# A change to a kernel

A Trainium2 kernel in raw Bass. Each change is traced through the code before it is run; then its result is given, and at the end why.

## The inputs

From the reference program:

~~~python
D_MODEL = 1024
BATCH = 1
SEQ = 512
DEPTH = 4
N_MIXERS = 3
EPS = 1e-6
N_GLA = (DEPTH + 2) // 3
N_SGU = (DEPTH + 1) // 3
N_FOX = DEPTH // 3
GLA_HEADS = 4
GLA_DK = D_MODEL // (2 * GLA_HEADS)
GLA_DV = D_MODEL // GLA_HEADS
GLA_KD = GLA_HEADS * GLA_DK
GLA_VD = GLA_HEADS * GLA_DV
GLA_RANK = 16
GLA_NORMALIZER = 16.0
GLA_CHUNK = 64
GLA_IN = 2 * GLA_KD + 2 * GLA_VD + GLA_RANK
SGU_WIDTH = D_MODEL
SGU_GROUPS = 4
SGU_GDIM = SGU_WIDTH // SGU_GROUPS
SGU_CHUNK = 128
SGU_IN = 3 * SGU_WIDTH
FOX_HEADS = 16
FOX_DH = 64
FOX_AD = FOX_HEADS * FOX_DH
FOX_BLOCK = 128
FOX_IN = 4 * FOX_AD + FOX_HEADS
FORGET_BIAS_INIT = 2.0
DEPTH_2 = 2
N_MIXERS_2 = 2
NEG_INF = -1e30
MIX_WIDTH = D_MODEL
TOK_WIDTH = 3 * MIX_WIDTH // 4
MEM_WIDTH = MIX_WIDTH // 4
DILATED_GROUPS = ((128, 1), (512, 4), (2048, 16))
ATT_HEAD_DIM = 64
ATT_HEADS = TOK_WIDTH // ATT_HEAD_DIM
HEADS_PER_GROUP = ATT_HEADS // len(DILATED_GROUPS)
BAND_BLOCK = 64
REL_BUCKETS = 32
REL_MAX_DIST = 1024
def setup_inputs(seed=0):
    out = dict(first_inputs(seed))
    for name, value in second_inputs(seed + 1).items():
        if name != "x":
            out[name + "_2"] = value
    return out
def setup_inputs(seed=0):
    import zlib
    import numpy as np
    out = dict(_drawn_inputs(seed))
    spreads = {}
    factors = {'fox_b_f': 75.176, 'dn_out_norm_2': 19.72, 'fox_g_q': 3.718, 'fox_g_k': 3.915}
    for name, (base, spread) in spreads.items():
        noise = np.random.default_rng([zlib.crc32(name.encode()), seed]).standard_normal(out[name].shape)
        drawn = base * np.exp(spread * noise) if base else spread * noise
        out[name] = jnp.asarray(drawn.astype(out[name].dtype))
    for name, factor in factors.items():
        out[name] = (out[name] * factor).astype(out[name].dtype)
    return out
~~~

## The kernel

This version passes the check below. Parts that the changes do not touch are left out, as marked.

~~~python
from contextlib import ExitStack
import concourse.bass as bass
from concourse import mybir
F32 = mybir.dt.float32
F32R = mybir.dt.float32r
I8 = mybir.dt.int8
ALU = mybir.AluOpType
ACT = mybir.ActivationFunctionType
AX = mybir.AxisListType.X
P = 128
S = 512
TT = S // P
D = 1024
KT = D // P
BW = 512
CK = 2
NS = 6
# ... lines 18 to 20 left out
GH, GDK, GDV = 4, 128, 256
GRANK = 16
LEVELS = [1, 2, 4, 8, 16, 32, 64]
SG, SGD = 4, 256
FH, FD = 16, 64
AH, AHG = 12, 4
DILS = (1, 4, 16)
HALF = 64
NBUCKET, MAXDIST = 32, 1024
MH, MD, ML = 4, 64, 256
NH = 6
# ... lines 32 to 39 left out
def program(nc, io, out):
    ctx = ExitStack()
    with ctx:
        def sb(name, shape, dt=F32):
            return ctx.enter_context(nc.sbuf_tensor(name, shape, dt))
        def sem(name):
            return ctx.enter_context(nc.semaphore(name))
        def sig(prefix, names):
            return Group(**{n: sem(f"{prefix}_{n}") for n in names.split()})
        PS = ctx.enter_context(nc.psum_tensor("PS", [P, 8, 512], F32))
        x = sb("x", [P, TT, D])
        with nc.sbuf_tensor("hT_a", [P, KT, S], F32) as hT_a, nc.sbuf_tensor("hT_b", [P, KT, S], F32) as hT_b:
            pass
        hT_hi = sb("hT_hi", [P, KT, S], F32R)
        hT_lo = sb("hT_lo", [P, KT, S], F32R)
        with nc.sbuf_tensor("w_raw", [P, NS, CK, BW], F32) as w_raw:
# ... lines 56 to 68 left out
        stat = sb("stat", [P, 64])
        tmp = sb("tmp", [P, D])
        ajunk = sb("ajunk", [P, BW])
        hf = tmp[:].rearrange("p (a s) -> p a s", a=2)
# ... lines 73 to 76 left out
        w_lodone = sem("w_lodone")
        w_used = sem("w_used")
        ps_evac = sem("ps_evac")
# ... lines 80 to 85 left out
        def then_dve(ins):
            own["dve"] += 1
            ins.then_inc(dve_own, 1)
            nc.vector.wait_ge(dve_own, own["dve"])
        def then_act(ins):
            own["act"] += 1
            ins.then_inc(act_own, 1)
            nc.scalar.wait_ge(act_own, own["act"])
# ... lines 94 to 105 left out
        def add_block(w, pieces, halves=False):
            kt = w.shape[0] // P
            first = len(chunks)
# ... lines 109 to 117 left out
        def add_out(w):
            nk = w.shape[0] // (P * CK)
            wk = w.rearrange("(k p) n -> p k n", p=P)
            ob = Group(first=len(chunks), body=[], win=[[], []], nk=nk)
# ... lines 122 to 131 left out
        def bank_set(b):
            return 4 * b.half
# ... lines 134 to 147 left out
        def act_feed(upto):
            for n in range(fed.act, min(upto + 1, len(chunks))):
                m = width(n)
                nc.scalar.wait_ge(w_landed[n % NS], landed_at[n])
                if n >= NS:
                    nc.scalar.wait_ge(w_used, n - NS + 1)
                nc.scalar.activation(w_hi[:, n % NS, :, 0:m], w_raw[:, n % NS, :, 0:m], ACT.Copy).then_inc(w_hidone, 1)
            fed.act = max(fed.act, upto + 1)
        def dve_feed(upto):
            for n in range(fed.dve, min(upto + 1, len(chunks))):
                m = width(n)
                nc.vector.wait_ge(w_hidone, n + 1)
                nc.vector.tensor_tensor(w_lo[:, n % NS, :, 0:m], w_raw[:, n % NS, :, 0:m],
                                        w_hi[:, n % NS, :, 0:m].bitcast(F32), ALU.subtract).then_inc(w_lodone, 1)
            fed.dve = max(fed.dve, upto + 1)
        def ahead(b):
            return b.last + NS - 1
# ... lines 165 to 168 left out
        def form_pass(form, n, c, k, a_hi, a_lo, start, stop):
            if form[0] == "T":
                _, bank, at = form
                w = slice(at, at + P)
                return triple(PS[:, bank, 0:a_hi.shape[2]], w_hi[:, n % NS, k, w], w_lo[:, n % NS, k, w],
                              a_hi[:, CK * c + k, :], a_lo[:, CK * c + k, :], start, stop)
            _, bank, order, t, at, m = form
            w = slice(at, at + m)
            return triple(PS[:, bank, 0:m], order(a_hi[:, CK * c + k, :], t), order(a_lo[:, CK * c + k, :], t),
                          w_hi[:, n % NS, k, w], w_lo[:, n % NS, k, w], start, stop)
        def pe_block(b, forms, a_hi, a_lo, act_ready=None):
            if b.before:
                nc.tensor.wait_ge(ps_evac, b.before.ev)
            for c in range(b.n):
                n = b.first + c
                nc.tensor.wait_ge(w_lodone, n + 1)
                if act_ready:
                    nc.tensor.wait_ge(*act_ready[c])
                for form in forms:
                    for k in range(CK):
                        mm = form_pass(form, n, c, k, a_hi, a_lo, c == 0 and k == 0, c == b.n - 1 and k == CK - 1)
                mm.then_inc(w_used, 1)
        def T_forms(b):
            return [("T", bank_set(b) + j, j * P) for j in range(4)]
        def natural_tile(a, t):
            return a[:, t * P:(t + 1) * P]
        def tok_forms(b, m=BW, at=0):
            return [("tok", bank_set(b) + t, natural_tile, t, at, m) for t in range(TT)]
# ... lines 197 to 234 left out
        NVEC = sum(m for _, m in vec_src)
        def vcol(name, at=0, n=KT):
            return vcols[:, vec[name] + at:vec[name] + at + n]
        vec_landed = sem("vec_landed")
        x_landed = sem("x_landed")
        consts = sem("consts")
        vecT_done = sem("vecT_done")
        vcols_done = sem("vcols_done")
# ... lines 243 to 250 stand in the diff
            for k in range(KT // 2):
                nc.sync.dma_start(first_mod[k], w[:, 2 * k:2 * k + 2, 0:4 * BW]).then_inc(m0_landed[k], 16)
        def act_loads():
            at = 0
            for src, n in vec_src:
                nc.scalar.dma_start(vrows[at:at + n, :], src).then_inc(vec_landed, 16)
                at += n
            nc.scalar.dma_start(conv_rows, io["dn_conv_2"].rearrange("a c (r p) -> (a c r) p", p=P)).then_inc(vec_landed, 16)
            nc.scalar.dma_start(band.table[0:NBUCKET, :], io["rel_bias_2"]).then_inc(band_in, 16)
            nc.scalar.dma_start(band.tabs[:], io["rel_onehot"].rearrange("g r n -> r g n")).then_inc(band_in, 16)
        def pool_setup():
# ... lines 262 to 270 left out
            for l, s in enumerate(LEVELS):
# ... lines 272 to 274 left out
                for v, lo, hi in ((a, 0, s - 1), (c, s, 2 * s - 1)):
# ... lines 276 to 278 left out
                    last = pool.affine_select(out=v, in_=v, compare_op=ALU.is_ge, fill=0.0, base=hi,
# ... lines 280 to 296 left out
            nc.vector.tensor_copy(conv_cols, PS[:, 7, P:P + CONV * 3 * NH])
            nc.vector.tensor_copy(identr[:], ident[0:32, 0:32])
            nc.vector.tensor_copy(vcols[:, 0:NVEC], PS[:, 7, 0:NVEC]).then_inc(vcols_done, 1)
        conv_rows = ajunk[0:CONV * 3 * NH, 0:P]
        conv_cols = vrows[:, 0:CONV * 3 * NH]
        def act_setup():
            nc.scalar.wait_ge(vcols_done, 1)
            nc.scalar.activation(cond[:], vcol("c"), ACT.Silu).then_inc(cond_done, 1)
# ... lines 305 to 313 stand in the diff
        m0_used = sem("m0_used")
        m_used = sem("m_used")
        m_row = sem("m_row")
        mfin = sem("mfin")
        modc_done = sem("modc_done")
        G_done = sem("G_done")
        macc_zero = sem("macc_zero")
        NMC = MB * KT
        MS = 4
        first = ExitStack()
        mraw = first.enter_context(nc.sbuf_tensor("mraw", [P, MS, 1, BW], F32))
        macc = first.enter_context(nc.sbuf_tensor("macc", [P, 3 * D], F32))
        G = first.enter_context(nc.sbuf_tensor("G", [P, D], F32))
        def region(stack, **shapes):
            e = ExitStack()
            made = {n: e.enter_context(nc.sbuf_tensor(f"{stack}_{n}", v[0], v[1] if len(v) > 1 else F32))
                    for n, v in shapes.items()}
            e.close()
            return Group(**made)
        start = region("start", xn=([P, TT, D],), mod=([P, 4, 4 * BW],), pad=([P, 2, BW],), tabs=([NBUCKET + 1, 3, 512],),
                       rows=([AHG, 3, 512],), table=([NBUCKET + 1, AH],))
        band = start
# ... lines 336 to 373 left out
        def dve_mod(s, b):
            if b >= len(mod_columns(s)):
                return
            if b == 0:
                nc.vector.wait_ge(m_row, mod_rows(s))
            m = mod_columns(s)[b][1]
            acc = macc[:, m * BW:(m + 1) * BW]
            for k in range(KT):
                n = (s - 1) * NMC + b * KT + k
                nc.vector.wait_ge(p_landed[n % MS], 16 * (n // MS + 1))
                nc.vector.scalar_tensor_tensor(out=acc, in0=mraw[:, n % MS, 0, :], scalar=cond[:, k:k + 1], in1=acc,
                                               op0=ALU.mult, op1=ALU.add).then_inc(m_used, 1)
                nc.vector.wait_ge(m_used, n + 1)
# ... lines 387 to 400 left out
        def dve_modfin(s, banks):
            v = PS[:, banks[0], 0:4 * KT].rearrange("p (j e) -> p j e", e=2)[:, :, 0]
            nc.vector.wait_ge(mfin, s + 1)
            if s < DEPTH:
                nc.vector.tensor_copy(modc[:, s % 2, 1, :], v[:, 0:KT])
                nc.vector.scalar_tensor_tensor(out=modc[:, s % 2, 0, :], in0=v[:, KT:2 * KT], scalar=1.0,
                                               in1=vcol("pre", KT * s), op0=ALU.add, op1=ALU.mult).then_inc(modc_done, 1)
            if s >= 1:
                for j in range(2):
# ... lines 410 to 416 stand in the diff
            q.region_free = (trans.tr, TT * (m + 1))
# ... lines 418 to 426 stand in the diff
                    nc.scalar.wait_ge(q.pre.tr, q.tb + nt)
                if k >= 2:
                    nc.scalar.wait_ge(q.pre.split, q.kb + k - 1)
                nc.scalar.activation(hf[:, k % 2, 0:nt * P], PS[:, k, 0:nt * P], ACT.Identity, scale=scale[:, k:k + 1],
                                     bias=0.0).then_inc(q.pre.hf, 1)
        def pre_dve(q, a_hi, a_lo, src, nt):
            for t in range(nt):
                nc.vector.wait_ge(q.pre.sd, q.tb + t + 1)
                then_dve(nc.vector.reciprocal(q.st[:, 12 + t:13 + t], q.st[:, 8 + t:9 + t]))
                nc.vector.tensor_scalar(q.xn[:, t, :], src[:, t, :], q.st[:, 12 + t:13 + t], None, ALU.mult).then_inc(q.pre.xnd, 1)
# ... lines 437 to 449 left out
        def trans_pe(cur, nxt, L):
            t_ = nc.tensor
            n0 = TT * L
# ... lines 453 to 542 left out
                    turn(2)
                unit(0, 2, 4)
                if cur:
                    turn(3)
                unit(1, 2, 4)
                unit(2, 0, 4)
                unit(3, 0, 4)
        def trans_act(cur, nxt, L):
# ... lines 551 to 574 stand in the diff
                if n0 + t:
                    a.wait_ge(trans.sp, n0 + t)
                if t == 0 and nxt.modulated:
                    a.wait_ge(*nxt.modulated)
                for k in range(KT):
                    ins = a.activation(tmp[:, k * P:(k + 1) * P], PS[:, 2 * t + k // 4, (k % 4) * P:(k % 4 + 1) * P],
                                       ACT.Identity, scale=nxt.scale[:, k:k + 1],
                                       bias=nxt.bias[:, k:k + 1] if nxt.bias is not None else 0.0)
                ins.then_inc(trans.ev, 1)
            f = nxt.ins[0].first if nxt else None
            if not nxt:
# ... lines 586 to 611 left out
        def trans_dve(cur, nxt, L):
            v = nc.vector
            n0 = TT * L
            def post(t):
# ... lines 616 to 621 left out
                for h in range(2):
                    ins = v.scalar_tensor_tensor(out=y[:, h * BW:(h + 1) * BW], in0=PS[:, 2 * t + h, :],
# ... lines 624 to 631 left out
            def split(t):
# ... lines 633 to 656 left out
            normed(1)
            split(0)
            post(2)
            split(1)
            normed(2)
            post(3)
            dve_feed(f + 2)
            normed(3)
# ... lines 665 to 715 stand in the diff
                    mm.then_inc(q.ot, 1)
                for h, g in heads:
# ... lines 718 to 723 stand in the diff
                    for l in range(NE):
                        c = NE * g + l
                        if c >= 2:
                            pe_.wait_ge(q.cp, c - 1)
                        if l:
                            pe_.wait_ge(q.kq, c + 1)
                        for t in range(TT):
                            ts = slice(t * P, (t + 1) * P)
# ... lines 732 to 744 stand in the diff
                    mm.then_inc(q.kv, 1)
                    if g:
                        pe_.wait_ge(q.on, g)
                    pe_.wait_ge(q.cp, NE * (g + 1))
                    pe_.wait_ge(q.qx, g + 1)
                    for t in range(TT):
                        o = PS[:, 5 + t // 2, (t % 2) * GDV:(t % 2 + 1) * GDV]
                        mm = pe_.matmul(o, r.AT[:, t, :], r.v[:, t, h * GDV:(h + 1) * GDV], start=True, stop=t == 0)
                        if t:
                            pe_.wait_ge(q.s, 3 * g + t)
                            mm = pe_.matmul(o, r.QX[:, t * P:(t + 1) * P], r.St[:, t - 1, :], start=False, stop=True)
                    mm.then_inc(q.o, 1)
# ... lines 757 to 795 stand in the diff
                                a.wait_ge(q.kv, g)
                            a.activation(r.KXT[:].rearrange("p t s -> p (t s)"), PS[:, 2, :], ACT.Copy).then_inc(q.kxs, 1)
# ... lines 798 to 816 stand in the diff
                    for l in range(NE):
# ... lines 818 to 823 stand in the diff
                                            bt[:, :, P - 1:P].to_broadcast([P, TT, P]), bt, ALU.subtract).then_inc(q.e, 1)
                            continue
                        s = LEVELS[l - 1]
                        ev = e.rearrange("p (n z s) -> p n z s", z=2, s=s)
                        bv = b_(h).rearrange("p (n z s) -> p n z s", z=2, s=s)
                        ref = bv[:, :, 0, s - 1:s].to_broadcast([P, S // (2 * s), s])
                        p.tensor_tensor(ev[:, :, 1, :], bv[:, :, 1, :], ref, ALU.subtract)
                        p.tensor_tensor(ev[:, :, 0, :], ref, bv[:, :, 0, :], ALU.subtract).then_inc(q.e, 1)
# ... lines 832 to 845 stand in the diff
                    then_dve(v.tensor_tensor(b_(h), b_(h), z_[:, h, :], ALU.subtract))
                    for t in range(TT):
# ... lines 848 to 853 stand in the diff
                        v.wait_ge(q.ot, g)
                    then_dve(v.reciprocal(stat[:, 52:56], stat[:, 44:48]))
                    for t in range(TT):
                        ins = v.tensor_scalar(r.o[:, t, :], PS[:, 5 + t // 2, (t % 2) * GDV:(t % 2 + 1) * GDV],
                                              stat[:, 52 + t:53 + t], None, ALU.mult)
                    ins.then_inc(q.on, 1)
                def gate(h, g):
# ... lines 861 to 870 stand in the diff
                        v.wait_ge(*((q.pe_e, c + 1) if l else (q.dg, g + 1)))
                        mask = ident[:].bitcast(mybir.dt.int32) if l == 0 else lvl[:, l - 1, :]
                        if l == 0 and g:
                            v.wait_ge(q.o, g)
                        if c:
                            v.wait_ge(q.cp, c)
                        v.copy_predicated(r.AT[:], mask.unsqueeze(1).to_broadcast([P, TT, P]),
                                          PS[:, l % 2, :].rearrange("p (t s) -> p t s", t=TT)).then_inc(q.cp, 1)
                    for l in range(NE):
                        c = NE * g + l
                        e = r.E[:, c % 2, :]
                        v.wait_ge(q.ex, c + 1)
                        if l == 0:
                            v.tensor_tensor(e, e, r.kT[:, h, :], ALU.mult).then_inc(q.kq, 1)
                            continue
                        s = LEVELS[l - 1]
                        ev = e.rearrange("p (n z s) -> p n z s", z=2, s=s)
                        for z, a in ((0, r.kT), (1, r.qT)):
                            ins = v.tensor_tensor(ev[:, :, z, :], ev[:, :, z, :],
                                                  a[:, h, :].rearrange("p (n z s) -> p n z s", z=2, s=s)[:, :, z, :], ALU.mult)
                        ins.then_inc(q.kq, 1)
                        copy_level(l - 1)
# ... lines 893 to 898 stand in the diff
                            gate(h - 1, g - 1)
                    copy_level(NE - 1)
                    v.wait_ge(q.kv, g + 1)
                    for t in range(3):
                        kv = PS[:, 3 + t // 2, (t % 2) * GDV:(t % 2 + 1) * GDV]
                        if t == 0:
                            ins = v.tensor_copy(r.St[:, 0, :], kv)
                        else:
                            ins = v.scalar_tensor_tensor(out=r.St[:, t, :], in0=r.St[:, t - 1, :], scalar=r.dec[:, t:t + 1],
# ... lines 908 to 916 stand in the diff
            q.st = stat
            norm_front(q, i)
            r = region(f"sgu{j}", v=([P, TT, D],), usT=([P, KT, S],), zt=([P, TT, S],), g=([P, D],), b=([P, D],),
                       ws=([P, SG, P],), wsT=([P, SG, P],), bs=([1, SG * P],), bn=([P, TT, 2, 6],), mv=([P, TT, 2],),
                       rs=([P, TT],))
            q.xn = region(f"sgu{j}x", xn=([P, TT, D],)).xn
            wb = project(io["sgu_w_in"][j], [2 * BW, 3 * BW, 0, BW, 4 * BW, 5 * BW])
            ob = add_out(io["sgu_w_out"][j])
            q.ins, q.ob, q.halves, q.tok = wb, ob, False, tok_forms(wb[0])
            q.modulated, q.scale, q.bias = (modc_done, i + 1), modc[:, i % 2, 0, :], modc[:, i % 2, 1, :]
            q.a_hi, q.a_lo, q.out_ready = hT_hi, hT_lo, None
            q.grow, q.g_ready = G, (G_done, i + 1)
            def load():
                for n in range(wb[0].first, wb[-1].last + 1):
                    sp_chunk(n)
                    if n == wb[0].first + NS - 1:
                        sp = nc.sync
# ... lines 934 to 1059 left out
        def fox_layer(i, j):
# ... lines 1061 to 1065 left out
            r = region(f"fox{j}", qT=([P, KT, S],), kT=([P, KT, S],), v=([P, TT, D],), szT=([P, KT, S],),
                       F=([FH, S],), FR=([P, 2, S],), cm=([P, P],), sums=([P, 4 * FH],), gains=([P, 8],),
                       st=([P, 3, 4],))
# ... lines 1069 to 1078 left out
            kinds = (4, 0, 1, 2, 3, 5, 6, 7)
            wb = project(w, [c * BW for c in kinds])
            ob = add_out(io["fox_w_out"][j])
# ... lines 1082 to 1087 left out
            def load():
                sp = nc.sync
# ... lines 1090 to 1101 left out
            def pe():
# ... lines 1103 to 1119 left out
                def scores(u):
# ... lines 1121 to 1123 left out
                    rows = slice(FD * (h % 2), FD * (h % 2) + FD)
# ... lines 1125 to 1140 left out
                def values(u):
# ... lines 1142 to 1145 left out
                    rows = slice(FD * (h % 2), FD * (h % 2) + FD)
# ... lines 1147 to 1159 left out
            def act():
                a = nc.scalar
                for n, b in zip(kinds, wb):
                    act_feed(ahead(b))
                    a.wait_ge(w_used, b.last + 1)
                    src = PS[:, bank_set(b):bank_set(b) + 4, :]
# ... lines 1166 to 1215 left out
            def dve():
# ... lines 1217 to 1234 left out
                def scale(u):
# ... lines 1236 to 1247 left out
                for u, (h, t) in enumerate(units):
# ... lines 1249 to 1251 left out
                        v.wait_ge(q.FR, h + 1)
                    if u >= 3:
                        v.wait_ge(q.pt, u - 2)
                    v.tensor_tensor_reduce(out=pb(u)[:, 0:n], in0=PS[:, u % 3, 0:n], in1=r.FR[:, h % 2, 0:n], scale=-1.0,
                                           scalar=-NEG, op0=ALU.add, op1=ALU.min, accum_out=r.st[:, u % 3, 0:1]).then_inc(q.ttr, 1)
                    if u >= 1:
                        scale(u - 1)
                scale(len(units) - 1)
# ... lines 1260 to 1266 stand in the diff
            else:
                nc.gpsimd.wait_ge(x_done, TT * DEPTH)
            nc.gpsimd.dma_start(grow.row[:], bass.AP(src.tensor, src.offset, [[0, P], [1, D]])).then_inc(grow.landed, 16)
        def mem_norm(m, raw, xn):
            q = Group(pre=mem_x, tb=2 * m, kb=KT * m, xn=xn, st=stat, raw=raw)
            return q
        NAT = lambda a, t: a[:, t * P:(t + 1) * P]
        BY4 = lambda a, t: a.rearrange("p (n r) -> p r n", r=4)[:, t, :]
        ORDER = (NAT, BY4, BY4)
        STRIDE = (1, 4, 4)
        su = sig("su", "sc ttr ex scl pt pts pv po")
        def softmax_units(units, u0, s0, p0, buf):
            Pb, PT, st = buf.P, buf.PT, buf.st
# ... lines 1280 to 1314 left out
            def act(out_view):
# ... lines 1316 to 1321 left out
                def take(w):
                    a.wait_ge(su.pv, w.u + 1)
                    dst, src = out_view(w, PS[:, 5 + w.pair % 2, :])
                    a.activation(dst, src, ACT.Copy).then_inc(su.po, 1)
# ... lines 1326 to 1337 left out
            def dve():
                v = nc.vector
                def scale(w):
# ... lines 1341 to 1356 left out
        def memory_units(r):
            units = []
            for h in range(MH):
                rows = slice(MD * (h % 2), MD * (h % 2) + MD)
                for t in range(TT):
                    s = (h * TT + t) % 4
                    units.append(Group(
                        q=r.qm[rows, h // 2, t * P:(t + 1) * P], k=r.mk[rows, h // 2, :], n=ML, bias=r.zero[:], norm=True,
                        v=[r.mv[:, k, h * MD:(h + 1) * MD] for k in range(ML // P)], rows=rows, t=t, local_pair=h // 2,
                        first=h % 2 == 0 and t == 0, last=h % 2 == 1 and t == TT - 1, g=3,
# ... lines 1367 to 1369 left out
        def att_layer(l):
# ... lines 1371 to 1385 left out
            kv = add_block(io["mem_w_kv_2"][0], [(0, 0, BW)])
            ob = add_out(io["att_w_out_2"][0])
# ... lines 1388 to 1391 left out
            def load():
                sp = nc.sync
# ... lines 1394 to 1398 left out
            for h in range(AH):
                g, hh = h // AHG, h % AHG
                rows = slice(64 * (h % 2), 64 * (h % 2) + 64)
                for t in range(TT):
# ... lines 1403 to 1411 left out
                    units.append(Group(
                        q=ORDER[g](r.qk[rows, h // 2, :], t), k=k, n=len(tiles) * P, bias=bias, norm=False,
                        v=[r.v[:, kt, h * 64:(h + 1) * 64] for kt in tiles], rows=rows, t=t, local_pair=h // 2,
                        first=h % 2 == 0 and t == 0, last=h % 2 == 1 and t == TT - 1, g=g,
# ... lines 1416 to 1418 left out
            mem = softmax_units(mu, len(units), 0, AH // 2, Group(P=r.P, PT=r.PT, st=None))
# ... lines 1420 to 1426 left out
            def pe():
                t_ = nc.tensor
                for n, b in list(enumerate(wb))[1:]:
                    s = bank_set(b)
                    if n < 3:
                        forms = T_forms(b)
                    elif n < 6:
                        forms = [("tok", s + t, ORDER[n - 3], t, 0, 256) for t in range(TT)]
                    else:
                        forms = [("T", s + j, j * P) for j in range(2)]
# ... lines 1437 to 1459 left out
            def act():
# ... lines 1461 to 1468 left out
                for n, b in enumerate(wb):
# ... lines 1470 to 1472 left out
                    if n < 3:
# ... lines 1474 to 1476 left out
                        else:
                            dst, src = evac_pair(b, 0, 4, r.qk[:, 4 * n:4 * n + 4, :])
# ... lines 1479 to 1502 left out
            def dve():
# ... lines 1504 to 1523 left out
                for g in range(3):
                    ins = v.tensor_tensor(Rn[:, g, :], Rn[:, g, :], low, ALU.subtract)
# ... lines 1526 to 1540 left out
        def ffn_layer(l, m):
# ... lines 1542 to 1549 left out
            ob = add_out(io["ffn_w_down_2"][m])
# ... lines 1551 to 1560 left out
            def act():
                a = nc.scalar
                for n, b in enumerate(wb):
# ... lines 1564 to 1567 left out
                    dst, src = evac_pair(b, 0, 2, r.sg[:])
# ... lines 1569 to 1595 left out
        def dn_layer(l):
# ... lines 1597 to 1609 left out
            r, f_, m_, d_ = overlays(
# ... lines 1611 to 1615 left out
                dict(hi=([P, KT, ML], F32R), lo=([P, KT, ML], F32R), qm=([P, 2, S],), mk=([P, 2, ML],), mv=([P, 2, ML],), zero=([P, ML],), P=([P, 3, ML],),
                     PT=([P, 2, ML],), mst=([P, 4, 4],)),
# ... lines 1618 to 1896 left out
            def dve():
# ... lines 1898 to 1900 left out
                for n, b in zip(kinds, wb):
# ... lines 1902 to 1906 left out
                    for tap in (2, 0, 1, 3, 4):
                        o = tap - CONV // 2
                        lo, hi = max(0, -o), S - max(0, o)
                        for j in range(tiles):
# ... lines 1911 to 1916 left out
                            else:
                                v.wait_ge(q.conv, step - tiles + 1)
                                ins = v.scalar_tensor_tensor(out=dst, in0=src, scalar=wc, in1=dst, op0=ALU.mult, op1=ALU.add)
# ... lines 1920 to 1944 left out
                for d in range(2):
                    ins = v.tensor_tensor(r.kd[:, :, NH * d:NH * d + NH], r.L[:, :, NH * d:NH * d + NH], r.G[:, d, :, :], ALU.subtract)
# ... lines 1947 to 1952 left out
                for h in range(NH + 1):
                    p = h % 2
                    if h < NH:
                        if h == 0:
                            v.wait_ge(q.nrm, L0 + 2 * NH)
                        for d in range(2):
                            v.wait_ge(q.gr, 2 * h + d + 1)
                            for c in range(TT):
                                ins = v.scalar_tensor_tensor(out=d_.AT[:, p, d, cs(c)], in0=PS[:, 2 + d, cs(c)],
# ... lines 1962 to 2105 left out
    arrays, io = {}, {}
# ... lines 2107 to 2109 left out
        io[name] = nc.dram_tensor(f"in_{name}", a.shape, mybir.dt.from_np(a.dtype), kind="ExternalInput").ap()
# ... lines 2111 to 2115 left out
~~~

## The check

Each version is built for the chip and then run in the instruction-level simulator with its race detector on. The run must end, and the outputs must be finite and agree with the reference within bounds. A version can fail by a data race, a semaphore race, a deadlock, NaN or inf, wrong values, a read of memory that it has not written, or a refusal by the build. The simulator fills memory that was never written with NaN and refuses most reads of bytes that still belong to an earlier tile.

## Change 1, to the kernel above

~~~diff
--- before.py
+++ after.py
@@ -243,8 +243,14 @@
         cond_done = sem("cond_done")
         band_in = sem("band_in")
         band_rows = sem("band_rows")
+        band_flat = sem("band_flat")
         band_out = sem("band_out")
         scr = [nc.dram_tensor(f"band{s}", (P, 512), F32, kind="Internal").ap() for s in range(AH)]
+        scr_rows = nc.dram_tensor("band_rows", (AH, 512), F32, kind="Internal").ap()
+        def sp_band(h):
+            if h == 0:
+                nc.sync.wait_ge(band_flat, 16)
+            nc.sync.dma_start(scr[h][:, :], bass.AP(scr_rows.tensor, h * 512, [[0, P], [1, 512]])).then_inc(band_out, 16)
         def sp_setup():
             nc.sync.dma_start(x[:], io["x"].rearrange("a (t p) d -> p (a t) d", p=P)).then_inc(x_landed, 16)
             w = io["w_mod"][0].rearrange("(k p) n -> p k n", p=P)
@@ -305,9 +311,7 @@
             nc.scalar.wait_ge(vecT_done, 2)
             nc.scalar.activation(band.rows[:], PS[0:AHG, 4:7, :], ACT.Copy).then_inc(band_rows, 1)
             nc.scalar.wait_ge(band_rows, 1)
-            for h in range(AH):
-                row = band.rows[h % AHG:h % AHG + 1, h // AHG, :]
-                nc.scalar.dma_start(scr[h][:, :].unsqueeze(0), row.unsqueeze(1).to_broadcast([1, P, 512])).then_inc(band_out, 16)
+            nc.scalar.dma_start(scr_rows.rearrange("(g h) n -> h g n", h=AHG), band.rows[:]).then_inc(band_flat, 16)
         MB = 3 * D // BW
         m0_landed = [sem(f"m0_landed{k}") for k in range(KT // 2)]
         p_landed = [sem(f"p_landed{s}") for s in range(4)]
@@ -410,7 +414,7 @@
                     g = G[:, j * BW:(j + 1) * BW]
                     ins = nc.vector.tensor_tensor(g, g, PS[:, banks[1 + j], :], ALU.mult)
                 ins.then_inc(G_done, 1)
-        trans = sig("trans", "out sq sd sx sdx xn tr ev sp")
+        trans = sig("trans", "out sd sdx xn tr ev sp")
         def norm_front(q, m):
             sides.n, sides.last = 0, [None, None]
             q.i, q.st = m, stat
@@ -418,9 +422,8 @@
         def pre_act(q, xw, scale, src, nt):
             for t in range(nt):
                 nc.scalar.wait_ge(*xw(t))
-                nc.scalar.activation(q.xn[:, t, :], src[:, t, :], ACT.Square, scale=float(D) ** -0.5,
-                                     accum_out=q.st[:, t:t + 1]).then_inc(q.pre.sq, 1)
-                nc.scalar.wait_ge(q.pre.sq, q.tb + t + 1)
+                then_act(nc.scalar.activation(q.xn[:, t, :], src[:, t, :], ACT.Square, scale=float(D) ** -0.5,
+                                              accum_out=q.st[:, t:t + 1]))
                 nc.scalar.activation(q.st[:, 8 + t:9 + t], q.st[:, t:t + 1], ACT.Sqrt, bias=eps[:]).then_inc(q.pre.sd, 1)
             for k in range(KT):
                 if k == 0:
@@ -551,24 +554,21 @@
             a = nc.scalar
             n0 = TT * L
             def squares(t):
-                n = n0 - TT + t
                 if t < TT - 1:
                     a.wait_ge(trans.out, (TT - 1) * (L - 1) + t + 1)
                 else:
                     a.wait_ge(w_used, cur.ob.last + 1)
                 junk = (nxt.xn if nxt else tail_junk)[:, t, :].rearrange("p (h c) -> p h c", h=2)
-                a.activation(junk, PS[:, 2 * t:2 * t + 2, :], ACT.Square, scale=float(D) ** -0.5,
-                             accum_out=stat[:, 16 + t:17 + t]).then_inc(trans.sq, 1)
-                a.wait_ge(trans.sq, n + 1)
+                then_act(a.activation(junk, PS[:, 2 * t:2 * t + 2, :], ACT.Square, scale=float(D) ** -0.5,
+                                      accum_out=stat[:, 16 + t:17 + t]))
                 a.activation(stat[:, 28 + t:29 + t], stat[:, 16 + t:17 + t], ACT.Sqrt, bias=eps[:]).then_inc(trans.sd, 1)
             def xsquares(t):
                 if cur:
                     a.wait_ge(x_done, n0 - TT + t + 1)
                 elif t == 0:
                     a.wait_ge(x_landed, 16)
-                a.activation(nxt.xn[:, t, :], x[:, t, :], ACT.Square, scale=float(D) ** -0.5,
-                             accum_out=stat[:, t:t + 1]).then_inc(trans.sx, 1)
-                a.wait_ge(trans.sx, n0 + t + 1)
+                then_act(a.activation(nxt.xn[:, t, :], x[:, t, :], ACT.Square, scale=float(D) ** -0.5,
+                                      accum_out=stat[:, t:t + 1]))
                 a.activation(stat[:, 8 + t:9 + t], stat[:, t:t + 1], ACT.Sqrt, bias=eps[:]).then_inc(trans.sdx, 1)
             def spread(t):
                 a.wait_ge(trans.tr, n0 + t + 1)
@@ -665,51 +665,93 @@
             dve_feed(f + 3)
             split(2)
             split(3)
-        gla_s = sig("gla", "lowTd wa2 lg lab b_done e ex kq pe_e dg cp kxs kv s o osq rstd on ot os at0 dec qx")
+        gla_s = sig("gla", "lowTd wa2 lg lab b_done e ex kq pe_e dg cp kxs kv s o rstd on ot os at0 dec qx fm fe szd")
         def gla_layer(i, j):
             q = Group(gla_s)
             norm_front(q, i)
             q.st = stat
             r = region(f"gla{j}", qT=([P, GH, S],), kT=([P, GH, S],), v=([P, TT, D],), szT=([P, KT, S],),
-                       lowT=([GRANK, S],), wa2=([GRANK, GH * GDK],), E=([P, 2, S],),
+                       b=([P, GH, S],), E=([P, 2, S],),
                        AT=([P, TT, P],), QX=([P, S],), KXT=([P, TT, P],), St=([P, 3, GDV],), o=([P, TT, GDV],),
                        dec=([P, TT],))
+            early = region(f"gla{j}e", qT=([P, GH, S],), kT=([P, GH, S],), v=([P, TT, D],), szT=([P, KT, S],),
+                           b=([P, 2, S],), lowT=([GRANK, S],), wa2=([GRANK, GH * GDK],), z=([P, GH, S],))
+            r.lowT, r.wa2 = early.lowT, early.wa2
             q.xn = region(f"gla{j}x", xn=([P, TT, D],)).xn
             w = io["gla_w_in"][j]
-            kinds = (2, 0, 1, 3, 4, 5)
+            kinds = (2, 0, 1, 4, 3, 5)
             wb = project(w, [c * BW for c in kinds])
+            V0, Q, K, Z0, V1, Z1 = wb
             ob = add_out(io["gla_w_out"][j])
             q.ins, q.ob, q.halves, q.tok = wb, ob, False, tok_forms(wb[0])
             q.modulated, q.scale, q.bias = (modc_done, i + 1), modc[:, i % 2, 0, :], modc[:, i % 2, 1, :]
-            q.a_hi, q.a_lo, q.out_ready = hT_hi, hT_lo, None
+            q.a_hi, q.a_lo, q.out_ready = hT_hi, hT_lo, lambda c: (q.os, KT * j + CK * c + CK)
             q.grow, q.g_ready = G, (G_done, i + 1)
             NE = 8
             g_small = w.rearrange("(k p) n -> p k n", p=P)[:, :, 6 * BW:6 * BW + GRANK]
             heads = [(h, GH * j + h) for h in range(GH)]
-            b_ = lambda h: hT_b[:, GH + h, :]
-            z_ = hT_a[:, GH:2 * GH, :]
+            b_ = lambda h: r.b[:, h, :]
+            z_ = early.z[:]
             LB = (7, 4, 5, 6)
+            units = [(Z0, 0), (Z0, 1), (Z0, 2), (Z0, 3), (V1, 0), (V1, 1), (V1, 2), (V1, 3), (Z1, 0), (Z1, 1), (Z1, 2), (Z1, 3)]
+            def unit_bank(u):
+                return (7, 2, 7)[u % 3]
+            def unit_made(u):
+                b, n = units[u]
+                return (w_used, b.last + 1) if n == 3 else (q.fm, 9 * j + 3 * (u // 4) + n + 1)
+            def unit_taken(u):
+                b, n = units[u]
+                return (ps_evac, b.ev) if n == 3 else (q.fe, 9 * j + 3 * (u // 4) + n + 1)
+            def szT_taken(k):
+                return unit_taken((0, 1, 2, 3, 8, 9, 10, 11)[k])
             def load():
                 small_load(2 * j, g_small, GRANK)
                 for n in range(wb[0].first, wb[-1].last + 1):
                     sp_chunk(n)
-                nc.sync.dma_start(r.wa2[:], io["gla_w_a2"][j]).then_inc(q.wa2, 16)
+                    if n == wb[0].first + NS - 1:
+                        nc.sync.wait_ge(*q.region_free)
+                        nc.sync.dma_start(r.wa2[:], io["gla_w_a2"][j]).then_inc(q.wa2, 16)
+                    if i == 0 and NS <= n < NS + AH:
+                        sp_band(n - NS)
                 for n in range(ob.first, ob.last + 1):
                     sp_chunk(n)
             def pe():
                 pe_ = nc.tensor
-                for kind, b in list(zip(kinds, wb))[1:]:
-                    pe_block(b, tok_forms(b) if kind == 3 else T_forms(b), hT_hi, hT_lo)
-                pe_.wait_ge(ps_evac, wb[-1].ev)
+                def part(b, forms, c):
+                    pe_.wait_ge(w_lodone, b.first + c + 1)
+                    for form in forms:
+                        for k in range(CK):
+                            mm = form_pass(form, b.first + c, c, k, hT_hi, hT_lo, c == 0 and k == 0, c == b.n - 1 and k == CK - 1)
+                    mm.then_inc(w_used, 1)
+                pe_block(Q, T_forms(Q), hT_hi, hT_lo)
+                pe_.wait_ge(ps_evac, V0.ev)
                 small_project(2 * j, GRANK)
+                k_forms = [T_forms(K)[f] for f in (0, 2, 3, 1)]
+                pe_.wait_ge(q.lowTd, j + 1)
+                part(K, k_forms, 0)
+                pe_.wait_ge(ps_evac, Q.ev)
                 pe_.wait_ge(q.wa2, 16 * (j + 1))
-                pe_.wait_ge(q.lowTd, j + 1)
                 for h, g in heads:
                     pe_.matmul(PS[:, LB[h], :], r.wa2[:, h * GDK:(h + 1) * GDK], r.lowT[:], start=True, stop=True).then_inc(q.lg, 1)
+                for c in range(1, K.n):
+                    part(K, k_forms, c)
+                def fill(u, s0, s1):
+                    b, n = units[u]
+                    bank = unit_bank(u)
+                    form = ("tok", bank, natural_tile, n, 0, BW) if b is V1 else ("T", bank, n * P)
+                    for s in range(s0, s1):
+                        c, k = s // CK, s % CK
+                        if k == 0 and n == 0:
+                            pe_.wait_ge(w_lodone, b.first + c + 1)
+                        mm = form_pass(form, b.first + c, c, k, hT_hi, hT_lo, s == 0, s == KT - 1)
+                        if n == 3 and k == CK - 1:
+                            mm.then_inc(w_used, 1)
+                    if n < 3 and s1 == KT:
+                        mm.then_inc(q.fm, 1)
                 def turn(g):
                     pe_.wait_ge(q.on, g + 1)
                     if g % GH:
-                        pe_.wait_ge(q.os, 2 * g)
+                        pe_.wait_ge(q.szd, 2 * g)
                     for t in range(TT):
                         for f in range(2):
                             mm = pe_.transpose(PS[:, 3 + f, t * P:(t + 1) * P], r.o[:, t, f * P:(f + 1) * P], ident[:])
@@ -718,6 +760,8 @@
                     pe_.wait_ge(q.kq, NE * g + 1)
                     if g:
                         pe_.wait_ge(q.kxs, g)
+                    if h:
+                        pe_.wait_ge(*unit_taken(3 * h - 2))
                     for t in range(TT):
                         mm = pe_.transpose(PS[:, 2, t * P:(t + 1) * P], r.E[:, 0, t * P:(t + 1) * P], ident[:])
                     mm.then_inc(q.pe_e, 1)
@@ -732,13 +776,22 @@
                             a, m = (r.kT[:, h, ts], r.qT[:, h, ts]) if l == 0 else (r.E[:, c % 2, ts], r.E[:, c % 2, ts])
                             mm = pe_.matmul(PS[:, l % 2, ts], a, m, start=True, stop=True)
                         mm.then_inc(q.pe_e if l else q.dg, 1)
+                        if l == 0:
+                            if h:
+                                pe_.wait_ge(*unit_taken(3 * h - 1))
+                            else:
+                                pe_.wait_ge(q.b_done, GH * (j + 1))
+                        if l == 3:
+                            pe_.wait_ge(q.kxs, g + 1)
+                        if l == 6:
+                            pe_.wait_ge(*unit_taken(3 * h))
+                        fill(3 * h + (0, 0, 0, 1, 1, 1, 2, 2)[l], *((0, 3), (3, 6), (6, 8), (0, 3), (3, 6), (6, 8), (0, 4), (4, 8))[l])
                         if l == 5 and h:
                             turn(g - 1)
-                    if h == 0:
-                        pe_.wait_ge(q.b_done, GH * (j + 1))
                     if g:
-                        pe_.wait_ge(q.os, 2 * g)
-                    pe_.wait_ge(q.kxs, g + 1)
+                        pe_.wait_ge(q.szd, 2 * g)
+                    if h == 2:
+                        pe_.wait_ge(*unit_taken(7))
                     for t in range(3):
                         mm = pe_.matmul(PS[:, 3 + t // 2, (t % 2) * GDV:(t % 2 + 1) * GDV], r.KXT[:, t, :],
                                         r.v[:, t, h * GDV:(h + 1) * GDV], start=True, stop=True)
@@ -757,39 +810,56 @@
                 pe_mod(i + 1, (2, 0, 1))
                 turn(heads[-1][1])
                 pe_.wait_ge(G_done, i + 1)
-                pe_.wait_ge(q.os, KT * (j + 1))
+                pe_.wait_ge(q.szd, KT * (j + 1))
             def act():
                 a = nc.scalar
-                for n, b in zip(kinds, wb):
-                    act_feed(ahead(b))
-                    a.wait_ge(w_used, b.last + 1)
-                    s = bank_set(b)
-                    if n == 0:
-                        a.activation(r.qT[:], PS[:, s:s + 4, :], ACT.Copy, scale=float(GDK) ** -0.5).then_inc(ps_evac, 1)
-                    elif n == 1:
-                        a.activation(r.kT[:], PS[:, s:s + 4, :], ACT.Copy).then_inc(ps_evac, 1)
-                    elif n < 4:
-                        a.activation(r.v[:, :, (n - 2) * BW:(n - 1) * BW], PS[:, s:s + 4, :], ACT.Copy).then_inc(ps_evac, 1)
-                    else:
-                        a.activation(r.szT[:, 4 * (n - 4):4 * (n - 3), :], PS[:, s:s + 4, :], ACT.Silu).then_inc(ps_evac, 1)
+                act_feed(ahead(V0))
+                a.wait_ge(w_used, V0.last + 1)
+                a.activation(r.v[:, :, 0:BW], PS[:, 0:4, :], ACT.Copy).then_inc(ps_evac, 1)
+                act_feed(ahead(Q))
+                a.wait_ge(w_used, Q.last + 1)
+                a.activation(r.qT[:], PS[:, 4:8, :], ACT.Copy, scale=float(GDK) ** -0.5).then_inc(ps_evac, 1)
+                act_feed(ahead(Q) + 1)
+                if i == 0:
+                    a.wait_ge(band_flat, 16)
                 for h, g in heads:
                     a.wait_ge(q.lg, g + 1)
                     ins = a.activation(z_[:, h, :], PS[:, LB[h], :], ACT.Abs, bias=vcol("b_a", GH * j + h, 1))
                 then_act(ins)
                 then_act(a.activation(z_, z_, ACT.Exp, scale=-1.0))
                 a.activation(z_, z_, ACT.Ln, bias=1.0).then_inc(q.lab, 1)
+                act_feed(ahead(K))
+                a.wait_ge(w_used, K.last + 1)
+                a.activation(r.kT[:], PS[:, 0:4, :], ACT.Copy).then_inc(ps_evac, 1)
+                act_feed(ahead(K) + 1)
+                def take(u):
+                    b, n = units[u]
+                    a.wait_ge(*unit_made(u))
+                    src = PS[:, unit_bank(u), :]
+                    if b is V1:
+                        ins = a.activation(r.v[:, n, BW:2 * BW], src, ACT.Copy)
+                    else:
+                        ins = a.activation(r.szT[:, n + (4 if b is Z1 else 0), :], src, ACT.Silu)
+                    ins.then_inc(ps_evac if n == 3 else q.fe, 1)
                 def squares(g):
                     a.wait_ge(q.o, g + 1)
                     for t in range(TT):
-                        a.activation(ajunk[:, 0:GDV], PS[:, 5 + t // 2, (t % 2) * GDV:(t % 2 + 1) * GDV], ACT.Square,
-                                     scale=float(GDV) ** -0.5, accum_out=stat[:, 40 + t:41 + t]).then_inc(q.osq, 1)
-                        a.wait_ge(q.osq, TT * g + t + 1)
+                        then_act(a.activation(ajunk[:, 0:GDV], PS[:, 5 + t // 2, (t % 2) * GDV:(t % 2 + 1) * GDV], ACT.Square,
+                                              scale=float(GDV) ** -0.5, accum_out=stat[:, 40 + t:41 + t]))
                     a.activation(stat[:, 44:48], stat[:, 40:44], ACT.Sqrt, bias=eps[:]).then_inc(q.rstd, 1)
                 for h, g in heads:
                     for l in range(NE):
                         c = NE * g + l
                         a.wait_ge(q.e, c + 1)
                         a.activation(r.E[:, c % 2, :], r.E[:, c % 2, :], ACT.Exp, scale=1 / 16).then_inc(q.ex, 1)
+                        if l == 0 and h:
+                            take(3 * h - 1)
+                        if l == 5:
+                            take(3 * h)
+                        if l == 7:
+                            take(3 * h + 1)
+                        for n in feed_at(h, l):
+                            act_feed(n)
                         if l == 1:
                             a.wait_ge(q.pe_e, NE * g + 1)
                             if g:
@@ -798,19 +868,23 @@
                         if l == 2:
                             if g:
                                 a.wait_ge(q.o, g)
+                            if h == 0:
+                                a.wait_ge(q.b_done, GH * (j + 1))
                             a.activation(r.dec[:], b_(h).rearrange("p (t s) -> p t s", t=TT)[:, :, P - 1], ACT.Exp,
                                          scale=1 / 16).then_inc(q.dec, 1)
                             a.activation(r.QX[:], b_(h), ACT.Exp, scale=1 / 16).then_inc(q.dec, 1)
                         if l == 3 and h:
                             squares(g - 1)
+                take(11)
+                act_feed(ob.first + 3)
                 squares(heads[-1][1])
+                act_feed(ob.first + 5)
+            def feed_at(h, l):
+                return [Z0.first + n for n, at in enumerate([None] * 6 + [(1, 2), (1, 3), (1, 4), (1, 5), (2, 5), (2, 6), (2, 7), (3, 0)])
+                        if at == (h, l)]
             def pool():
                 p = nc.gpsimd
                 pool_mod(i + 1)
-                p.wait_ge(ps_evac, wb[-1].ev)
-                if i == 0:
-                    p.wait_ge(band_out, 16 * AH)
-                p.memset(r.AT[:], 0.0).then_inc(q.at0, 1)
                 for h, g in heads:
                     p.wait_ge(q.b_done, g + 1)
                     bt = b_(h).rearrange("p (t s) -> p t s", t=TT)
@@ -818,6 +892,11 @@
                         c = NE * g + l
                         if c >= 2:
                             p.wait_ge(q.pe_e, c - 1)
+                        if h == 0 and l == 1:
+                            p.wait_ge(q.e, NE * g + 1)
+                            p.wait_ge(q.b_done, g + 3)
+                            p.memset(r.AT[:], 0.0).then_inc(q.at0, 1)
+                            p.wait_ge(q.at0, j + 1)
                         e = r.E[:, c % 2, :]
                         if l == 0:
                             p.tensor_tensor(e.rearrange("p (t s) -> p t s", t=TT),
@@ -832,14 +911,18 @@
             def dve():
                 v = nc.vector
                 small_dve(2 * j, GRANK)
-                for m, b in enumerate(wb):
-                    dve_feed(ahead(b))
-                    if m < MB - 1:
-                        dve_mod(i + 1, m)
+                dve_mod(i + 1, 0)
+                dve_feed(ahead(V0))
+                dve_mod(i + 1, 1)
+                dve_feed(ahead(Q) - 2)
+                dve_mod(i + 1, 2)
+                dve_feed(ahead(Q))
                 v.wait_ge(small.mm, 2 * j + 1)
                 v.tensor_copy(r.lowT[:], PS[0:GRANK, 1, :]).then_inc(q.lowTd, 1)
-                dve_mod(i + 1, MB - 1)
-                v.wait_ge(q.at0, j + 1)
+                dve_feed(ahead(Q) + 1)
+                dve_mod(i + 1, 3)
+                dve_mod(i + 1, 4)
+                dve_mod(i + 1, 5)
                 v.wait_ge(q.lab, j + 1)
                 for h, g in heads:
                     then_dve(v.tensor_scalar(b_(h), PS[:, LB[h], :], vcol("b_a", GH * j + h, 1), 0.0, ALU.add, ALU.min))
@@ -848,6 +931,10 @@
                         ts = slice(t * P, (t + 1) * P)
                         ins = v.tensor_tensor_scan(b_(h)[:, ts], ones[:], b_(h)[:, ts], 0.0, ALU.mult, ALU.add)
                     ins.then_inc(q.b_done, 1)
+                dve_feed(ahead(K))
+                dve_feed(ahead(K) + 1)
+                v.wait_ge(q.at0, j + 1)
+                v.wait_ge(ps_evac, K.ev)
                 def normalise(g):
                     v.wait_ge(q.rstd, g + 1)
                     if g % GH:
@@ -861,10 +948,15 @@
                     v.wait_ge(q.ot, g + 1)
                     for f in range(2):
                         k = 2 * h + f
-                        then_dve(v.scalar_tensor_tensor(out=hf[:, f, :], in0=PS[:, 3 + f, :], scalar=vcol("g_head", KT * j + k, 1),
-                                                        in1=r.szT[:, k, :], op0=ALU.mult, op1=ALU.mult))
-                        then_dve(v.tensor_copy(hT_hi[:, k, :], hf[:, f, :]))
-                        v.tensor_tensor(hT_lo[:, k, :], hf[:, f, :], hT_hi[:, k, :].bitcast(F32), ALU.subtract).then_inc(q.os, 1)
+                        v.wait_ge(*szT_taken(k))
+                        v.scalar_tensor_tensor(out=r.szT[:, k, :], in0=PS[:, 3 + f, :], scalar=vcol("g_head", KT * j + k, 1),
+                                               in1=r.szT[:, k, :], op0=ALU.mult, op1=ALU.mult).then_inc(q.szd, 1)
+                def operand(h):
+                    v.wait_ge(w_used, Z1.last + 1)
+                    v.wait_ge(q.szd, KT * j + 2 * h + 2)
+                    for k in (2 * h, 2 * h + 1):
+                        then_dve(v.tensor_copy(hT_hi[:, k, :], r.szT[:, k, :]))
+                        v.tensor_tensor(hT_lo[:, k, :], r.szT[:, k, :], hT_hi[:, k, :].bitcast(F32), ALU.subtract).then_inc(q.os, 1)
                 for h, g in heads:
                     def copy_level(l):
                         c = NE * g + l
@@ -893,6 +985,8 @@
                         if l == 3:
                             v.wait_ge(q.dec, 2 * g + 2)
                             v.tensor_tensor(r.QX[:], r.QX[:], r.qT[:, h, :], ALU.mult).then_inc(q.qx, 1)
+                        for n in feed_at(h, l):
+                            dve_feed(n)
                         if l == 4 and h:
                             normalise(g - 1)
                         if l == 6 and h:
@@ -908,9 +1002,15 @@
                                                          in1=kv, op0=ALU.mult, op1=ALU.add)
                         ins.then_inc(q.s, 1)
                         v.wait_ge(q.s, 3 * g + t + 1)
-                normalise(heads[-1][1])
+                for h in range(GH - 1):
+                    operand(h)
+                    dve_feed(ob.first + 2 + h)
+                    if h == 1:
+                        normalise(heads[-1][1])
                 dve_modfin(i + 1, (2, 0, 1))
                 gate(*heads[-1])
+                operand(GH - 1)
+                dve_feed(ob.first + 5)
             return Group(q=q, load=load, pe=pe, act=act, pool=pool, dve=dve)
         def sgu_layer(i, j):
             q = sig(f"sgu{j}", "rows ws_in ws_masked wsT wsTd bs_in st_done us mix os lsd vn")
@@ -1260,7 +1360,7 @@
                 gate(NP - 1)
             return Group(q=q, load=load, pe=pe, act=act, pool=pool, dve=dve)
         grow = Group(landed=sem("grow_landed"))
-        mem_x = sig("mem", "landed sq sd xnd tr hf split")
+        mem_x = sig("mem", "landed sd xnd tr hf split")
         def pool_gain(l, src):
             if l > DEPTH:
                 nc.gpsimd.wait_ge(x_done, TT * l)
~~~

### Trace

1. Hunks in order.
- Band: adds `band_flat`, DRAM `scr_rows` and `sp_band`. ACT flattens `band.rows` with one DMA, and SP broadcasts into `scr[h]`.
- dve_modfin/norm: drops `trans.sq`/`sx` and `pre.sq`, using `then_act`.
- GLA region: `r.b` replaces `hT_b`, and the `early` overlay holds `lowT`, `wa2`, `z`. Kinds become 2,0,1,4,3,5, with 12 fill units in banks 7,2,7.
- load: `wa2` moves earlier, and `sp_band` runs at n=6..17.
- PE: `part`, `fill`, new `unit_taken` waits, and `szd` for `os`.
- ACT: `take(u)` and `feed_at`. Pool: AT memset moves to h=0, l=1. DVE: feeds, `gate` into `szT`, new `operand`.
- `mem_x` loses `sq`.

2. Overlay bytes. qT 8192, kT 8192, v 16384 and szT 16384 end at 49152. `r.b` is 49152..57344, E ..61440, AT ..63488, QX ..65536. `early.lowT` is 53248..55296 (b[2]), wa2 ..57344 (b[3]), z 57344..65536. Can DVE write b[2] while PE reads lowT? DVE waits `q.lab`, which ACT raises after `q.lg` for all four heads. Closed. E[0] lies on z[0], and Pool waits `b_done, g+1`. E[1] and AT lie on z[1], z[2], and Pool waits `b_done, g+3`. QX lies on z[3], and ACT waits `b_done, GH*(j+1)`. All closed.

3. Layer 0 start region: xn 16384, mod to 49152, pad to 53248, tabs to 59392, rows to 65536. z overlays rows, whose DMA reader is covered by ACT's `wait_ge(band_flat, 16)`. wa2 overlays tabs. The SP wait on `trans.tr` comes after PE's setup reads, since PE matmuls complete in program order. Row h of `scr_rows` is g*4+hh, the same element as `rows[h % 4, h // 4]`. SP waits for the full 16 before reading it. The att layer's wait on `band_out` is left out; its total is still 16*12.

4. Chunk feeding, layer 0: V0 0-3, Q 4-7, K 8-11, Z0 12-15, V1 16-19, Z1 20-23, ob from 24. ACT feeds 8, 12, then 13 after w_used 8. The lg matmuls need only chunk 8 fed and wa2. `act_feed(16)` needs w_used 11, which K's parts give with lodone already at 14. `act_feed(17)` needs 12. Does Z0 being held for four units starve the ring? Six slots hold 12-17. Unit 3 at h=1 frees 12..15 in l=0..2, and ACT feeds 18..21 at (1,2)..(1,5), needing 13..16. Unit 7 frees 16..19, and 22..25 are fed at (2,5)..(3,0), needing 17..20. Unit 8 at (2,7) needs lodone 24, fed at (2,6). No cycle.

5. DVE's `l == 0` branch ends in `continue`. Is chunk 25 at (3,0) never fed by DVE? `fed.dve` stays at 25, and `dve_feed(ob.first + 2)` covers 25 and 26. Closed.

6. Units and counts. `q.fm` gives 1..3, 4..6, 7..9 for Z0, V1, Z1. The fourth unit uses w_used and ps_evac, so ps_evac still rises in block order. V1 is needed from h=2, and PE waits `unit_taken(7)` before kv. `gate` writes szT[k] after units 0,1,2,3,8,9,10,11. `hT_hi` is rewritten by `operand` only after `w_used, Z1.last + 1`. `out_ready` for chunk c asks os 2c+2, the two k rows that chunk reads. How the unseen part of trans_pe calls it is left out.

7. Fill banks per head: unit 3h in bank 7 (l 0-2), 3h+1 in bank 2 (l 3-5), 3h+2 in bank 7 (l 6-7).
- Bank 7 reuse at l=0 waits taken(3h-1), and at l=6 taken(3h).
- Bank 2 at l=3 waits `kxs, g + 1`; the next head's transposes wait taken(3h-2).
- At h=0 the bank 7 logits are covered by b_done 4.
- These close within the head loop.

8. What follows the last head? Unit 10 = (Z1, 2), bank (7,2,7)[1] = 2. PE fills it at h=3, l=3..5. ACT reads it by `if l == 7: take(3 * h + 1)`, issued after the Exp that raises `ex` to 32. After `q.o`, PE runs `pe_mod(i + 1, (2, 0, 1))`, and `dve_modfin` reads `PS[:, banks[0], ...]`, so `pe_mod` writes bank 2. Is ACT's read ordered before that write?

9. PE waits from the last level on, g=3:
- `kq` 32 comes from DVE after `ex` 32, which precedes take(10) on ACT.
- `szd, 2*g` = 6 comes from gate(2), which waited units 8 and 9 only.
- `cp` 32 follows kq and pe_e. `qx` 4 comes from l=3. `on` 3 comes from normalise at l=4, on squares at l=3. `q.s` is DVE after kv.
- The l=6 wait is taken(9), and taken(7) belongs to h=2.

None is raised by ACT after take(10) or depends on it. DVE's waits for unit 10 (`szT_taken(6)`) stand in `gate(*heads[-1])`, after `dve_modfin`, which itself waits for pe_mod.

10. Did the old code need such a wait? Its last bank 2 reader was the KXT copy, guarded by `pe_.wait_ge(q.kxs, g + 1)`. That wait still covers KXT, while the new reader comes later in the same bank. The body of `pe_mod` is left out. Its visible inputs are the macc sums, produced much earlier by DVE, and it takes only `s` and `banks`; no argument names a GLA fill. The Trainium skill's PSUM page makes a TensorE write against a ScalarE read of one bank and quadrant a collision unless a semaphore separates them.

11. Unit 11 in bank 7: the next writer is the output projection, after `szd, KT*(j+1)`, and gate(3) waited for unit 11. Closed. Banks 0 and 1 for pe_mod are covered by cp 32. Banks 3 and 4 in the last turn follow `szd` and q.s, through `q.on`.

12. The feed ring, overlays and counts close. The open place is bank 2: ACT's `take(10)` against PE's `pe_mod`, with no visible wait between them, met first in layer 0. It is an ordering fault, found by the detector even if ACT usually finishes early. Remaining doubt rests on the unseen body of pe_mod. Forecast: a data race on PSUM bank 2.

Verdict before the run: it fails with a data race (chance of passing: 35 in 100).

### Result

The version failed with a data race.

~~~text
PsumBankConflict: PSUM bank conflict (core 0): PE WRITE(PS) and the earlier Activation READ(PS) both use PSUM bank 2, partitions 0-31, and nothing orders them: the earlier instruction is Activation instruction #159 and engine PE is only synchronized with Activation instructions through #158.
Prior Instruction I-1932 : ACT Activation wait:S[gla_fm]>=9 out=[dt.float32@gla0_szT_set+3072:[[4096, 128], [1, 512]]] in=[dt.float32@PS_set+1024:[[4096, 128], [1, 512]], 0, 1, 0] func=ActivationFunctionType.Silu  update:S[gla_fe]++1
Current Instruction I-6266 :  PE Matmult wait:S[m_used]>=48 out=[dt.float32@PS_set+1024:[[4096, 128], [1, 1]]] in=[dt.float32@ones_set:[[128, 128], [1, 1]], dt.float32@macc_set:[[3072, 128], [1, 128]]] start_tensor_calc=True stop_tensor_calc=True tile_size=(128, 128) tile_position=(0, 0) 
~~~

## Trying a fix

Steps 8 to 10 found this: Activation #159, the Silu into `gla0_szT` waiting `gla_fm` 9, is `take(10)`; the PE Matmult waiting only `m_used` 48 is `pe_mod`'s write of bank 2. PE is synchronized through #158, so it needs `unit_taken(10)` before `pe_mod`.

~~~diff
--- before.py
+++ after.py
@@ -808,4 +808,5 @@
                             mm = pe_.matmul(o, r.QX[:, t * P:(t + 1) * P], r.St[:, t - 1, :], start=False, stop=True)
                     mm.then_inc(q.o, 1)
+                pe_.wait_ge(*unit_taken(10))
                 pe_mod(i + 1, (2, 0, 1))
                 turn(heads[-1][1])
~~~

`unit_taken(10)` is `q.fe` at 9 * j + 9, raised by the very Silu that reads bank 2, for both GLA layers. ACT needs only PE's fill at h=3, l=5 and the Exp of l=7, both fed before this wait, so no cycle appears. Bank 7 stays covered through `szd`. The remaining risk is a second fault in the left-out output projection or its use of `out_ready`, which the stop hid. Chance of passing: 77 in 100.

The patched version passed the check.

The pass confirms that `pe_.wait_ge(*unit_taken(10))` orders ACT's read of bank 2 before `pe_mod`, with no deadlock or hidden second fault in the check; the patched version was not run on a chip. The patch cures the fault with one wait and keeps the whole change. PE now issues nothing of `pe_mod` or of the last `turn` until that Silu has read bank 2.

## Why change 1 failed

The Trainium skill's PSUM page sets the rule: two engines on one bank and quadrant need a semaphore between them. Before the change the KXT copy was bank 2's last reader in the head loop, and `pe_.wait_ge(q.kxs, g + 1)` covered it. On a chip an overlap would raise `PSUM_COLLISION`, and the colliding read would mostly return wrong data; a write that landed before the read would also give the Silu wrong input. Whether either happens there was not tried.

The trace in hindsight. The forecast of a data race on bank 2 was right. Steps 8 and 9 decided it, and both hold: ACT reads unit 10 after the Exp that PE follows, and no later PE wait needs that read.

Step 10 rested on the left-out body of `pe_mod`; the message settles that it writes bank 2 without a wait that covers ACT's read of unit 10. The patched version adds a single wait and passes, so the closures of the feed ring, overlays and bank 7 stood up in the simulator. Step 6 left the use of `out_ready` inside `trans_pe` unseen; no fault showed there. The trace named no second fault, and none appeared. Step 4 is wrong that the `lg` matmuls need only chunk 8 fed and `wa2`: PE also waits for `ps_evac` at `Q.ev` and for `q.lowTd`, which DVE raises only after `dve_feed(ahead(Q))`, chunk 12. ACT feeds chunk 12 once `w_used` is 7, which Q's first three chunks give, so that closure still stands.

To carry over. When work is slotted into a PSUM bank between its existing users, find the last read of that bank by another engine before each next writer, and check that the writer's waits cover that read, by its own semaphore or by a later signal that is ordered after it. A wait that reaches only an earlier instruction of the reading engine is not enough.
